# Transformer layer with three attention kinds and a squared-ReLU MLP

A Trainium2 kernel in Tile, and a series of changes to it. Each change is traced through the code, then its result is given.

The kernel projects 512 tokens of width 2048, runs gated linear attention in four chunks, causal attention with a forget bias and attention over a memory, then applies the gates, the output projection and the MLP. Large products split each float32 operand into a float32r `hi` and `lo` and add three matmuls per step in a PSUM bank (`mm3`). The output and MLP products use a seven-product block scheme in `multiply`, whose left operands stay in `left` and whose right operands are formed from `wr` tiles and split into `wm` tiles. Results pass through "st" tiles of the pool `mp` to DRAM or back into `left`. Tile orders all engines and DMAs from the accesses of each tile, and pools opened after `att.close()` and `ws.close()` reuse the attention phase's SBUF.

## The inputs

The reference program's inputs, by name, type and shape:

~~~text
x: float32 [1, 512, 2048]
mem: float32 [1, 256, 2048]
attn_norm_g: float32 [2048]
w_in: float32 [2048, 6164]
gla_a_w2: float32 [16, 512]
gla_a_b: float32 [512]
fox_f_b: float32 [4]
fox_q_norm_g: float32 [128]
fox_k_norm_g: float32 [128]
mem_norm_g: float32 [2048]
w_mem_kv: float32 [2048, 1024]
mem_q_norm_g: float32 [128]
mem_k_norm_g: float32 [128]
out_norm_g: float32 [2048]
w_out: float32 [2048, 2048]
mlp_norm_g: float32 [2048]
w_up: float32 [2048, 8192]
w_down: float32 [8192, 2048]
~~~

## The kernel

This version passes the check below.

~~~python
from contextlib import ExitStack
import concourse.bass as bass
import concourse.tile as tile
from concourse import mybir
from concourse.masks import make_identity
from concourse._compat import with_exitstack
F32 = mybir.dt.float32
FR = mybir.dt.float32r
I32 = mybir.dt.int32
AF = mybir.ActivationFunctionType
ALU = mybir.AluOpType
AX = mybir.AxisListType
S = 512
D = 2048
NT = S // 128
NK = D // 128
M = 256
MT = M // 128
DFF = 4 * D
NCH = DFF // 2048
NG = DFF // 1024
FENCE = 224
SCRATCH = 2048
STAGES = 7
A11, A12, A22, S1, S2, S3, S4 = range(7)
OPERAND = {1: A11, 2: A12, 3: S4, 4: A22, 5: S1, 6: S2, 7: S3}
EPS = 1e-6
GH, DK, DV = 8, 64, 128
FH = 4
MH = 4
FOX_SCALE = 128.0 ** -0.5
NEG = -1e30
AHEAD = 3000
GLA_AHEAD = 300
GROUPS = ["gq", "gk", "gv0", "gv1", "gg0", "gg1", "fq", "fk", "fv", "fg", "mq", "mg"]
@with_exitstack
def hybrid_layer(
    ctx: ExitStack,
    tc: tile.TileContext,
    xT: bass.AP,
    x: bass.AP,
    memT: bass.AP,
    w_in: bass.AP,
    w_small: bass.AP,
    w_mem: bass.AP,
    w_out: bass.AP,
    w_up: bass.AP,
    w_down: bass.AP,
    w2b: bass.AP,
    cols: bass.AP,
    f_b: bass.AP,
    out: bass.AP,
):
    nc = tc.nc
    V, A, G, T = nc.vector, nc.scalar, nc.gpsimd, nc.tensor
    const = ctx.enter_context(tc.tile_pool(name="const", bufs=1))
    dram = ctx.enter_context(tc.tile_pool(name="dram", bufs=1, space=bass.MemoryType.DRAM))
    big = ctx.enter_context(tc.tile_pool(name="big", bufs=4))
    ws = ctx.enter_context(ExitStack())
    act = ws.enter_context(tc.tile_pool(name="act", bufs=NK))
    wp = ws.enter_context(tc.tile_pool(name="wp", bufs=2))
    att = ctx.enter_context(ExitStack())
    ac = att.enter_context(tc.tile_pool(name="ac", bufs=1, side="right"))
    pg = ctx.enter_context(tc.tile_pool(name="pg", bufs=4, space=bass.MemoryType.PSUM))
    pa = ctx.enter_context(tc.tile_pool(name="pa", bufs=4, space=bass.MemoryType.PSUM))
    A.preload_act_table_set("natural_log_exp_and_others")
    def gbank(name):
        return pg.tile([128, 512], F32, tag="g", name=name)
    def abank(name):
        return pa.tile([128, 512], F32, tag="a", name=name)
    colt = const.tile([128, 68], F32, name="colt")
    with tc.high_priority(offset=AHEAD):
        nc.sync.dma_start(colt, cols)
    g_attn, g_mem, g_out, g_mlp = (colt[:, 16 * i : 16 * i + 16] for i in range(4))
    g_fq, g_fk, g_mq, g_mk = (colt[:, 64 + i : 65 + i] for i in range(4))
    ident = const.tile([128, 128], F32, name="ident")
    make_identity(nc, ident)
    wide = ac.tile([128, S], F32, name="wide")
    G.memset(wide, 1.0)
    G.affine_select(wide[:, :128], wide[:, :128], [[1, 128]], ALU.is_ge, 0.0, base=0, channel_multiplier=-1)
    one_c = wide[:, S - 1 : S]
    tri16 = ac.tile([128, 128], F32, name="tri16")
    G.memset(tri16, 1.0 / 16)
    G.affine_select(tri16, tri16, [[1, 128]], ALU.is_ge, 0.0, base=0, channel_multiplier=-1)
    suf16 = ac.tile([128, 128], F32, name="suf16")
    G.memset(suf16, 1.0 / 16)
    G.affine_select(suf16, suf16, [[-1, 128]], ALU.is_gt, 0.0, base=0, channel_multiplier=1)
    cmask = ac.tile([128, S], mybir.dt.bfloat16, name="cmask")
    G.memset(cmask, 0.0)
    G.affine_select(
        cmask[:, S - 128 :], cmask[:, S - 128 :], [[-1, 128]], ALU.is_ge, NEG, base=0, channel_multiplier=1
    )
    rows_c = ac.tile([49, 512], F32, name="rows_c")
    rows_r_ = ac.tile([96 + FH, 512], FR, name="rows_r"); rows_r = rows_r_[64:, :]
    A.mul(rows_r, wide[64 : 96 + FH, :], 0.0)
    ch, cl = rows_r[:FH, :], rows_r[32:, :]
    pick = ac.tile([96 + FH, FH], F32, name="pick")
    V.tensor_add(pick[64:, :], ident[64 : 96 + FH, 64 : 64 + FH], ident[64 : 96 + FH, 96 : 96 + FH])
    negid_ = ac.tile([96 + FH, FH], FR, name="negid")
    negid = negid_[64:, :]
    A.mul(negid, pick[64:, :], -1.0)
    sel = ac.tile([128, 2], F32, name="sel")
    G.memset(sel, 0.0)
    G.memset(sel[0:64, 0:1], 1.0)
    G.memset(sel[64:128, 1:2], 1.0)
    LEVELS = [128, 64, 32, 16, 8, 4, 2]
    lmask = ac.tile([128, len(LEVELS), 64], F32, name="lmask")
    G.memset(lmask, 1.0)
    for li, B in enumerate(LEVELS):
        nb, hb = 128 // B, B // 2
        m = lmask[:, li, :]
        G.affine_select(m, m, [[-B, nb], [0, hb]], ALU.is_ge, 0.0, base=0, channel_multiplier=1)
        G.affine_select(m, m, [[B, nb], [0, hb]], ALU.is_gt, 0.0, base=hb, channel_multiplier=-1)
    fbt = const.tile([FH, 1], F32, name="fbt")
    nc.sync.dma_start(fbt, f_b)
    w2t = rows_c[32:49, :]
    nc.sync.dma_start(w2t, w2b)
    def bigt(shape, name, dt=F32):
        return big.tile(shape, dt, tag="big", name=name)
    def rsqrt(dst, ss, n, inv, name):
        s, y, z = (const.tile([128, n], F32, name=f"{v}_{name}", tag=f"rs_{v}{n}", bufs=2) for v in "syz")
        V.tensor_scalar(s, ss, inv, EPS, op0=ALU.mult, op1=ALU.add)
        A.activation(y, s, AF.Ln)
        A.activation(y, y, AF.Exp, scale=-0.5)
        V.tensor_mul(z, y, y)
        V.tensor_mul(z, z, s)
        V.tensor_scalar(z, z, -0.5, 1.5, op0=ALU.mult, op1=ALU.add)
        V.tensor_mul(dst, y, z)
    def wtile(src, name, n=1024, parts=1):
        with tc.high_priority(offset=AHEAD):
            raw = wp.tile([128, n], F32, tag="raw", name=f"raw_{name}", bufs=3)
            hi = wp.tile([128, n], FR, tag="hi", name=f"hi_{name}")
            lo = wp.tile([128, n], FR, tag="lo", name=f"lo_{name}")
            for i in range(parts):
                cs = slice(i * n // parts, (i + 1) * n // parts)
                nc.sync.dma_start(raw[:, cs], src[:, cs])
                A.copy(hi[:, cs], raw[:, cs])
                V.tensor_sub(lo[:, cs], raw[:, cs], hi[:, cs].bitcast(F32))
        return hi, lo
    def mm3(ps, ah, al, bh, bl, start, stop, on=False):
        T.matmul(ps, lhsT=ah, rhs=bh, start=start, stop=False, skip_group_check=on)
        T.matmul(ps, lhsT=ah, rhs=bl, start=False, stop=False, skip_group_check=on)
        T.matmul(ps, lhsT=al, rhs=bh, start=False, stop=stop, skip_group_check=on)
    def act_pair(name, n=512):
        hi = act.tile([128, n], FR, tag="ahi", name=f"ahi_{name}")
        lo = act.tile([128, n], FR, tag="alo", name=f"alo_{name}")
        return hi, lo
    def split_gain(src, gain, hi, lo):
        A.activation(hi, src, AF.Copy, scale=gain)
        V.scalar_tensor_tensor(lo, src, gain, hi.bitcast(F32), op0=ALU.mult, op1=ALU.subtract)
    tp = att.enter_context(tc.tile_pool(name="tp", bufs=2, side="right"))
    op = att.enter_context(tc.tile_pool(name="op", bufs=1, side="right"))
    TAGS = dict(ta=3, tb=2, tc=3, td=2, bT=1, eb=1, rbx=1)
    def tmp(name, tag, n=512, dt=F32):
        return tp.tile([128, n], dt, tag=tag, name=name, bufs=TAGS[tag])
    xh, xl = [], []
    xacc = tmp("xacc", "eb")
    def x_tile(k):
        if k == len(xh):
            with tc.high_priority(offset=AHEAD):
                raw = tmp(f"xraw_{k}", "ta")
                nc.sync.dma_start(raw, xT[k])
                hi, lo = act_pair(f"x{k}")
                split_gain(raw, g_attn[:, k : k + 1], hi, lo)
                add_squares(xacc, raw, k == 0, f"x{k}")
            xh.append(hi)
            xl.append(lo)
        return xh[k], xl[k]
    def add_squares(acc, raw, first, name):
        if first:
            A.activation(acc, raw, AF.Square)
        else:
            sq = tmp(f"sq_{name}", "tb", raw.shape[1])
            A.activation(sq, raw, AF.Square)
            V.tensor_add(acc, acc, sq)
    def token_rstd(acc, n, name):
        ss = abank(f"ss_{name}")
        for t in range(n):
            T.matmul(ss[:, t : t + 1], lhsT=acc[:, t * 128 : t * 128 + 128], rhs=one_c, start=True, stop=True)
        r = const.tile([128, n], F32, name=f"r_{name}")
        rsqrt(r, ss[:, :n], n, 1.0 / D, name)
        return r
    def head_rms(src, nh, name, hd=128):
        sq = tmp(f"sq_{name}", "tb", nh * hd)
        A.activation(sq, src, AF.Square)
        ss = tp.tile([128, nh], F32, tag="hss", name=f"hss_{name}")
        V.tensor_reduce(ss, sq.rearrange("p (h d) -> p h d", h=nh), AX.X, ALU.add)
        r = tp.tile([128, nh], F32, tag="hr", name=f"hr_{name}", bufs=4)
        rsqrt(r, ss, nh, 1.0 / hd, name)
        return r
    def normed_T(ps, rstd, gain, scale, dst, name, raw=None):
        raw = tmp(f"raw_{name}", "ta") if raw is None else raw
        with tc.high_priority(offset=AHEAD):
            if name[-1] in "02":
                A.activation(raw, ps, AF.Copy, scale=rstd)
            else:
                V.tensor_scalar(raw, ps, rstd, None, op0=ALU.mult)
        r = head_rms(raw, 4, name)
        nrm = tmp(f"nrm_{name}", "tc")
        V.tensor_mul(
            nrm.rearrange("p (h d) -> p h d", h=4),
            raw.rearrange("p (h d) -> p h d", h=4),
            r.unsqueeze(2).broadcast_to([128, 4, 128]),
        )
        tps = abank(f"tps_{name}")
        for h in range(4):
            T.transpose(tps[:, h * 128 : h * 128 + 128], nrm[:, h * 128 : h * 128 + 128], ident)
        V.tensor_scalar(
            dst, tps.rearrange("p (h t) -> p h t", h=4), gain, scale, op0=ALU.mult, op1=ALU.mult
        )
    def project(*groups, turned=False, first=False, bank=gbank):
        banks = [[(abank if i else bank)(f"{g}_{t}") for t in range(NT)] for i, g in enumerate(groups)]
        for kp in range(NK // 2):
            for ps, group in zip(banks, groups):
                wh, wl = wtile(w_in[GROUPS.index(group), kp], f"{group}{kp}", parts=2 if first and not kp else 1)
                for kk in range(2):
                    k = 2 * kp + kk
                    ah, al = x_tile(k)
                    for t in range(NT):
                        if turned:
                            cs = slice(kk * 512 + t * 128, kk * 512 + t * 128 + 128)
                            mm3(ps[t], wh[:, cs], wl[:, cs], ah, al, k == 0, k == NK - 1)
                        else:
                            cs = slice(kk * 512, kk * 512 + 512)
                            sl = slice(t * 128, t * 128 + 128)
                            mm3(ps[t], ah[:, sl], al[:, sl], wh[:, cs], wl[:, cs], k == 0, k == NK - 1)
        return [p for ps in banks for p in ps]
    def rs_x(t):
        return xrstd[:, t : t + 1]
    def heads4(ap):
        return ap.rearrange("p (h d) -> p h d", h=4)
    o = op.tile([128, NT, D], F32, name="o")
    def attend(n, logits, rowmax, v, dst, name):
        av = abank(f"av_{name}")
        sm = tp.tile([128, 4], F32, tag="sm", name=f"sm_{name}", bufs=2)
        nmx = tp.tile([128, 4], F32, tag="nmx", name=f"nmx_{name}", bufs=2)
        for h in range(4):
            lg = abank(f"lg_{name}_{h}")
            logits(h, lg)
            src = rowmax(h, lg, nmx[:, h : h + 1])
            p = tmp(f"p_{name}_{h}", "tb")
            A.activation(
                p[:, : n * 128], src[:, : n * 128], AF.Exp, bias=nmx[:, h : h + 1], accum_out=sm[:, h : h + 1]
            )
            pT = abank(f"pT_{name}_{h}")
            for s in range(n):
                T.transpose(pT[:, s * 128 : s * 128 + 128], p[:, s * 128 : s * 128 + 128], ident)
            pTs = tmp(f"pTs_{name}_{h}", "tc")
            A.copy(pTs[:, : n * 128], pT[:, : n * 128])
            for s in range(n):
                T.matmul(
                    av[:, h * 128 : h * 128 + 128], lhsT=pTs[:, s * 128 : s * 128 + 128], rhs=v(s, h),
                    start=s == 0, stop=s == n - 1,
                )
        rc = tp.tile([128, 4], F32, tag="rc", name=f"rc_{name}", bufs=2)
        V.reciprocal(rc, sm)
        V.tensor_mul(heads4(dst), heads4(av), rc.unsqueeze(2).broadcast_to([128, 4, 128]))
    kq = project("gk", "gq", turned=True, first=True)
    xrstd = token_rstd(xacc, NT, "x")
    kTs = bigt([128, NT, 512], "kTs")
    qTs = bigt([128, NT, 512], "qTs")
    for p in range(4):
        V.tensor_copy(kTs[:, :, p * 128 : p * 128 + 128], kq[p].rearrange("p (c t) -> p c t", c=NT))
        A.mul(qTs[:, :, p * 128 : p * 128 + 128], kq[4 + p].rearrange("p (c t) -> p c t", c=NT), DK ** -0.5)
    wsh, wsl = wtile(w_small, "small", NK * 48)
    wsh, wsl = (w.rearrange("p (k c) -> p k c", c=48) for w in (wsh, wsl))
    sps = abank("small")
    for k in range(NK):
        mm3(sps[:48, :], wsh[:, k, :], wsl[:, k, :], xh[k], xl[k], k == 0, k == NK - 1)
    def spread(r, dst, name):
        sp = abank(f"spread_{name}")
        for t in range(NT):
            dg = tmp(f"dg_{name}_{t}", "td", 128)
            V.tensor_scalar(dg, ident, r[:, t : t + 1], None, op0=ALU.mult)
            T.matmul(sp[:, t * 128 : t * 128 + 128], lhsT=wide[:, 128:256], rhs=dg, start=True, stop=True)
        V.tensor_copy(dst, sp)
    rbx = tmp("rbx", "rbx")
    spread(xrstd, rbx, "x")
    for p in range(4):
        for w in (kTs, qTs):
            wt = w[:, :, p * 128 : p * 128 + 128]
            V.tensor_mul(wt, wt, rbx.rearrange("p (c t) -> p c t", c=NT))
    def log_sigmoid(dst, z, e):
        n = z.shape[0]
        A.activation(e, z, AF.Abs)
        A.activation(e, e, AF.Exp, scale=-1.0)
        A.activation(e, e, AF.Ln, bias=one_c[:n, :])
        V.scalar_tensor_tensor(dst, z, 0.0, e, op0=ALU.min, op1=ALU.subtract)
    rows_v = ac.tile([49, S], F32, name="rows_v")
    cT, gaT = rows_v[:FH, :], rows_v[32:49, :]
    G.memset(gaT, 1.0)
    V.tensor_mul(gaT[:16, :], sps[32:48, :], rbx[32:48, :])
    lfT = tmp("lfT", "td")[:FH, :]
    lfe = tmp("lfe", "ta")[:FH, :]
    V.tensor_mul(lfT, sps[:FH, :], rbx[:FH, :])
    V.tensor_scalar(lfT, lfT, fbt, None, op0=ALU.add)
    log_sigmoid(lfT, lfT, lfe)
    lps = abank("lf")
    for t in range(NT):
        T.transpose(lps[:, t * FH : t * FH + FH], lfT[:, t * 128 : t * 128 + 128], ident[:FH, :FH])
    lf = ac.tile([128, NT * FH], F32, name="lf")
    V.tensor_copy(lf, lps[:, : NT * FH])
    cps = abank("cT")
    for t in range(NT):
        T.matmul(
            cps[:FH, t * 128 :], lhsT=lf[:, t * FH : t * FH + FH], rhs=wide[:, : S - t * 128],
            start=t == 0, stop=t == NT - 1,
        )
    V.tensor_copy(cT, cps[:FH, :])
    A.copy(ch, cT)
    V.tensor_sub(cl, cT, ch.bitcast(F32))
    for i in range(2):
        ps = project(f"gv{i}")
        for t in range(NT):
            A.activation(o[:, t, i * 512 : i * 512 + 512], ps[t], AF.Copy, scale=rs_x(t))
    sc = op.tile([128, GH, 128], F32, name="scores")
    G.memset(sc, 0.0)
    qls = [op.tile([128, 4, 2, 64], F32, name=f"ql{i}") for i in range(2)]
    for ql in qls:
        G.memset(ql, 0.0)
    state = tmp("state", "rbx")
    with tc.high_priority(offset=GLA_AHEAD):
        for c in range(NT):
            qT, kT = qTs[:, c, :], kTs[:, c, :]
            zps = abank(f"z_{c}")
            T.matmul(zps, lhsT=gaT[:, c * 128 : c * 128 + 128], rhs=w2t, start=True, stop=True)
            g = tmp(f"g_{c}", "td")
            log_sigmoid(g, zps, tmp(f"ge_{c}", "ta"))
            bps = abank(f"b_{c}")
            for p in range(4):
                T.matmul(
                    bps[:, p * 128 : p * 128 + 128], lhsT=g[:, p * 128 : p * 128 + 128], rhs=tri16,
                    start=True, stop=True,
                )
            bT = tmp(f"bT_{c}", "bT")
            A.copy(bT, bps)
            eb = tmp(f"eb_{c}", "eb")
            A.activation(eb, bps, AF.Exp)
            if c < NT - 1:
                lps = abank(f"bl_{c}")
                T.matmul(lps, lhsT=suf16, rhs=g, start=True, stop=True)
                kd = tmp(f"kd_{c}", "td")
                A.activation(kd, lps, AF.Exp)
                kps = abank(f"k_{c}")
                for p in range(4):
                    T.transpose(kps[:, p * 128 : p * 128 + 128], kT[:, p * 128 : p * 128 + 128], ident)
                V.tensor_mul(kd, kd, kps)
            for li, B in enumerate(LEVELS):
                nb, hb = 128 // B, B // 2
                name = f"{c}_{B}"
                bv = bT.rearrange("p (n b) -> p n b", b=B)
                ref = bv[:, :, hb - 1 : hb].broadcast_to([128, 4 * nb, hb])
                e = tmp(f"e_{name}", "ta")
                ev = e.rearrange("p (n b) -> p n b", b=B)
                V.tensor_sub(ev[:, :, :hb], ref, bv[:, :, :hb])
                V.tensor_sub(ev[:, :, hb:], bv[:, :, hb:], ref)
                A.activation(e, e, AF.Exp)
                ql = qls[li % 2]
                for s in range(2):
                    rows = slice(s * 64, s * 64 + 64)
                    V.tensor_mul(
                        ql[rows, :, s, :].rearrange("p h (n b) -> p h n b", b=hb),
                        qT[rows, :].rearrange("p (h n b) -> p h n b", h=4, b=B)[:, :, :, hb:],
                        e[rows, :].rearrange("p (h n b) -> p h n b", h=4, b=B)[:, :, :, hb:],
                    )
                V.tensor_mul(e, e, kT)
                lp = abank(f"lp_{name}")
                for p in range(4):
                    T.matmul(
                        lp[:, p * 128 : p * 128 + 128], lhsT=e[:, p * 128 : p * 128 + 128],
                        rhs=ql[:, p, :, :].rearrange("p s i -> p (s i)"), start=True, stop=True,
                    )
                V.copy_predicated(
                    sc.rearrange("p h (n b) -> p h n b", b=B)[:, :, :, hb:],
                    lmask[:, li, :].bitcast(I32).rearrange("p (n b) -> p n b", b=hb).unsqueeze(1)
                    .broadcast_to([128, GH, nb, hb]),
                    lp.rearrange("p (h n b) -> p h n b", h=GH, b=hb),
                )
            qk = tmp(f"qk_{c}", "ta")
            G.tensor_tensor(qk, qT, kT, op=ALU.mult)
            dps = abank(f"dg_{c}")
            for p in range(4):
                T.matmul(
                    dps[:, 2 * p : 2 * p + 2], lhsT=qk[:, p * 128 : p * 128 + 128], rhs=sel, start=True, stop=True
                )
            dg = tp.tile([128, GH], F32, tag="dg", name=f"dg_{c}")
            V.tensor_copy(dg, dps[:, :GH])
            if c:
                qe = tmp(f"qe_{c}", "tc")
                V.tensor_mul(qe, qT, eb)
            ops = [abank(f"o_{c}_{i}") for i in range(2)]
            for h in range(GH):
                p, s = h // 2, (h % 2) * 64
                dst = ops[h % 2][:, p * 128 : p * 128 + 128]
                if c:
                    T.matmul(
                        dst, lhsT=qe[s : s + 64, p * 128 : p * 128 + 128],
                        rhs=state[s : s + 64, p * 128 : p * 128 + 128], start=True, stop=False,
                    )
                T.matmul(dst, lhsT=sc[:, h, :], rhs=o[:, c, h * 128 : h * 128 + 128], start=c == 0, stop=True)
            if c < NT - 1:
                sps = abank(f"st_{c}")
                for h in range(GH):
                    p, s = h // 2, (h % 2) * 64
                    T.matmul(
                        sps[s : s + 64, p * 128 : p * 128 + 128], lhsT=kd[:, h * 64 : h * 64 + 64],
                        rhs=o[:, c, h * 128 : h * 128 + 128], start=True, stop=True,
                    )
                if c == 0:
                    V.tensor_copy(state, sps)
                else:
                    for p in range(4):
                        cs = slice(p * 128, p * 128 + 128)
                        V.scalar_tensor_tensor(
                            state[:, cs], state[:, cs], eb[:, p * 128 + 127 : p * 128 + 128], sps[:, cs],
                            op0=ALU.mult, op1=ALU.add,
                        )
            for h in range(GH):
                hc = o[:, c, h * 128 : h * 128 + 128]
                V.scalar_tensor_tensor(
                    hc, hc, dg[:, h : h + 1], ops[h % 2][:, (h // 2) * 128 : (h // 2) * 128 + 128],
                    op0=ALU.mult, op1=ALU.add,
                )
    fqT = bigt([128, 4, S], "fqT")
    ps = project("fq")
    for t in range(NT):
        normed_T(ps[t], rs_x(t), g_fq, FOX_SCALE, fqT[:, :, t * 128 : t * 128 + 128], f"fq{t}", o[:, t, 1024:1536])
    fkT = bigt([128, 4, S], "fkT")
    ps = project("fk")
    for t in range(NT):
        normed_T(ps[t], rs_x(t), g_fk, 1.0, fkT[:, :, t * 128 : t * 128 + 128], f"fk{t}", o[:, t, 1024:1536])
    ps = project("fv")
    for t in range(NT):
        A.activation(o[:, t, 1024:1536], ps[t], AF.Copy, scale=rs_x(t))
    for t in reversed(range(NT)):
        n = (t + 1) * 128
        def fox_logits(h, lg, t=t, n=n):
            T.matmul(
                lg[:, :n], lhsT=fqT[:, h, t * 128 : t * 128 + 128], rhs=fkT[:, h, :n], start=True, stop=False
            )
            T.matmul(
                lg[:, :n], lhsT=negid[:, h : h + 1].broadcast_to([32 + FH, 128]), rhs=rows_r[:, :n],
                start=False, stop=True,
            )
        def fox_max(h, lg, nmx, t=t, n=n):
            ls = tmp(f"ls_{t}_{h}", "ta")
            V.tensor_tensor_reduce(
                ls[:, :n], lg[:, :n], cmask[:, S - n :], 1.0, 0.0, ALU.add, ALU.max, accum_out=nmx
            )
            V.tensor_scalar(nmx, nmx, -1.0, None, op0=ALU.mult)
            return ls
        attend(
            t + 1, fox_logits, fox_max,
            lambda s, h: o[:, s, 1024 + h * 128 : 1024 + h * 128 + 128],
            o[:, t, 1024:1536], f"f{t}",
        )
    ps = project("mq")
    mqT = bigt([128, 4, S], "mqT")
    for t in range(NT):
        normed_T(ps[t], rs_x(t), g_mq, FOX_SCALE, mqT[:, :, t * 128 : t * 128 + 128], f"mq{t}", o[:, t, 1536:2048])
    mps = [[gbank(f"mkv_{m}_{n}") for n in range(2)] for m in range(MT)]
    macc = tmp("macc", "eb", M)
    for k in range(NK):
        with tc.high_priority(offset=AHEAD):
            mt = tmp(f"memT_{k}", "ta", M)
            nc.sync.dma_start(mt, memT[k])
            mh, ml = (tp.tile([128, M], FR, tag=f"mem{p}", name=f"mem{p}_{k}") for p in "hl")
            split_gain(mt, g_mem[:, k : k + 1], mh, ml)
            add_squares(macc, mt, k == 0, f"mem{k}")
        wh, wl = wtile(w_mem[k], f"mem{k}")
        for n in range(2):
            for m in range(MT):
                sl = slice(m * 128, m * 128 + 128)
                cs = slice(n * 512, n * 512 + 512)
                mm3(mps[m][n], mh[:, sl], ml[:, sl], wh[:, cs], wl[:, cs], k == 0, k == NK - 1)
    with tc.high_priority(offset=AHEAD):
        mrstd = token_rstd(macc, MT, "mem")
    mkv = bigt([128, 2, 1024], "mkv")
    mkT = mkv[:, 0, :].rearrange("p (h m) -> p h m", h=MH)
    mv = mkv[:, 1, :].rearrange("p (m c) -> p m c", m=MT)
    for m in range(MT):
        normed_T(mps[m][0], mrstd[:, m : m + 1], g_mk, 1.0, mkT[:, :, m * 128 : m * 128 + 128], f"mk{m}")
        with tc.high_priority(offset=AHEAD):
            A.activation(mv[:, m, :], mps[m][1], AF.Copy, scale=mrstd[:, m : m + 1])
    def mem_max(h, lg, nmx):
        V.tensor_reduce(nmx, lg[:, :M], AX.X, ALU.max, negate=True)
        return lg
    for t in range(NT):
        attend(
            MT,
            lambda h, lg, t=t: T.matmul(
                lg[:, :M], lhsT=mqT[:, h, t * 128 : t * 128 + 128], rhs=mkT[:, h, :], start=True, stop=True
            ),
            mem_max,
            lambda s, h: mv[:, s, h * 128 : h * 128 + 128],
            o[:, t, 1536:2048], f"m{t}",
        )
    left = {i: [bigt([128, 2048], f"left{i}{p}", FR) for p in "hl"] for i in (A11, S1)}
    out_op = {i: dram.tile([128, 2048], F32, name=f"oo_{i}") for i in range(7) if i not in left}
    def split_left(i, cs, src):
        hi, lo = (v[:, cs] for v in left[i])
        A.copy(hi, src)
        V.tensor_sub(lo, src, hi.bitcast(F32))
    def fetch(i, cs, src):
        nc.sync.dma_start(left[i][1][:, cs].bitcast(F32), src)
    def resplit(i, cs):
        split_left(i, cs, left[i][1][:, cs].bitcast(F32))
    def block_sums(a11, a12, a21, a22, temp):
        s1, s2, s4, s3 = (temp(v) for v in ("s1", "s2", "s4", "s3"))
        yield A11, a11
        V.tensor_add(s1, a21, a22)
        yield S1, s1
        V.tensor_sub(s2, s1, a11)
        yield S2, s2
        V.tensor_sub(s4, a12, s2)
        yield S4, s4
        V.tensor_sub(s3, a11, a21)
        yield S3, s3
        yield A12, a12
        yield A22, a22
    def halves(ap):
        return ap.rearrange("p (j t) -> p j t", j=2)
    rbg = tmp("rbg", "rbx")
    spread(xrstd, rbg, "g")
    gates = (("gg0", True), ("gg1", True), ("fg", False), ("mg", False))
    def turned_heads(n):
        ot = o[:, :, n * 512 : n * 512 + 512]
        for t in range(NT):
            r = head_rms(ot[:, t, :], 4, f"on_{n}_{t}")
            V.tensor_mul(heads4(ot[:, t, :]), heads4(ot[:, t, :]), r.unsqueeze(2).broadcast_to([128, 4, 128]))
        banks = [abank(f"ot_{n}_{i}") for i in range(4)]
        for i, tps in enumerate(banks):
            for t in range(NT):
                T.transpose(tps[:, t * 128 : t * 128 + 128], ot[:, t, i * 128 : i * 128 + 128], ident)
        for i, tps in enumerate(banks):
            A.activation(ot[:, i, :], tps, AF.Copy, scale=g_out[:, 4 * n + i : 4 * n + i + 1])
        return ot
    heads_of = {0: turned_heads(0)}
    for n, (group, silu) in enumerate(gates):
        if n < 3:
            heads_of[n + 1] = turned_heads(n + 1)
        ot = heads_of[n]
        ps = project(group, turned=True, bank=gbank if n < 3 else abank)
        for i in range(4):
            z = tmp(f"z_{group}_{i}", "ta")
            e = tmp(f"ee_{group}_{i}", "tc")
            V.tensor_mul(z, ps[i], rbg)
            log_sigmoid(e, z, e)
            A.activation(e, e, AF.Exp)
            if silu:
                V.tensor_mul(e, e, z)
            V.tensor_mul(ot[:, i, :], ot[:, i, :], e)
        def temp(v):
            return halves(tmp(f"{v}_{group}", "td" if v in ("s2", "s4") else "tb"))
        cs = slice(n * 512, n * 512 + 512)
        for i, src in block_sums(ot[:, :2, :256], ot[:, 2:, :256], ot[:, :2, 256:], ot[:, 2:, 256:], temp):
            if i in left:
                hi, lo = (halves(v[:, cs]) for v in left[i])
                A.copy(hi, src)
                V.tensor_sub(lo, src, hi.bitcast(F32))
            else:
                nc.gpsimd.dma_start(halves(out_op[i][:, cs]), src)
    att.close()
    ws.close()
    pad = ctx.enter_context(tc.tile_pool(name="pad", bufs=1, side="right"))
    fence = pad.tile([128, FENCE // 4], F32, name="fence")
    G.memset(fence, 0.0)
    ap = ctx.enter_context(tc.tile_pool(name="ap", bufs=1, side="right", reuse_waits="tile"))
    wm = ctx.enter_context(tc.tile_pool(name="wm", bufs=4, reuse_waits="tile"))
    wr = ctx.enter_context(tc.tile_pool(name="wr", bufs=6, reuse_waits="tile"))
    mp = ctx.enter_context(tc.tile_pool(name="mp", bufs=STAGES, reuse_waits="tile"))
    for i in (S2, S4, S3, A12, A22):
        left[i] = [ap.tile([128, 2048], FR, name=f"left{i}{p}") for p in "lh"][::-1]
    ssq = const.tile([128, NT, 4], F32, name="ssq")
    rstd = const.tile([128, NT], F32, name="rstd")
    hd = [[dram.tile([128, 2, 512], F32, name=f"hd_{r}_{n}") for n in range(4)] for r in range(2)]
    due = []
    def stage(name):
        return mp.tile([128, 1024], F32, tag="st", name=name)
    ORDER = (1, 5, 6, 3, 7, 2, 4)
    def multiply(name, src, after, inside=None, lead=False):
        def load(r, c, s):
            raw = wr.tile([128, 2048], F32, tag="raw", name=f"raw_{name}_{r}{c}{s}")
            nc.sync.dma_start(raw, src[s, r, c])
            return raw
        t, b12, b22, b21 = [], [], [], []
        def sub(dst, a, b, parts=(slice(0, 2048),)):
            for cs in parts:
                V.tensor_sub(dst[:, cs], a[:, cs], b[:, cs])
        def prepare(p, s):
            if p == 1:
                t.append(load(0, 0, s))
            elif p == 5:
                b12.append(load(0, 1, s))
                sub(t[s], b12[s], t[s], (slice(0, 1024),) if lead and s else (slice(0, 2048),))
            elif p == 6:
                b22.append(load(1, 1, s))
                sub(t[s], b22[s], t[s])
            elif p == 7:
                sub(b12[s], b22[s], b12[s])
            elif p == 2:
                b21.append(load(1, 0, s))
            elif p == 4:
                sub(t[s], b21[s], t[s])
        steps = [(p, q) for p in ORDER for q in range(4)]
        if lead:
            steps[:8] = [(1, 0), (1, 1), (1, 2), (5, 0), (5, 1), (5, 2), (1, 3), (5, 3)]
        chain = {}
        for p, q in steps:
            first = p in (1, 5, 2)
            if q == 0:
                with tc.high_priority(offset=AHEAD):
                    for s in range(2):
                        prepare(p, s)
                if first:
                    chain[p] = [(gbank if p == 1 else abank)(f"acc_{name}_{p}_{i}") for i in range(2)]
            acc = chain[p if first else 5 if p == 3 else 1]
            raw = {1: t, 5: t, 6: t, 4: t, 3: b22, 7: b12, 2: b21}[p][q // 2]
            with tc.high_priority(offset=AHEAD):
                if lead and (p, q) == (5, 3):
                    sub(raw, b12[1], raw, (slice(1024, 2048),))
                both = wm.tile([128, 2048], FR, tag="hl", name=f"hl_{name}_{p}{q}")
                hi, lo = both[:, :1024], both[:, 1024:]
                part = raw[:, q % 2 * 1024 : q % 2 * 1024 + 1024]
                A.copy(hi, part)
                V.tensor_sub(lo, part, hi.bitcast(F32))
            for u in range(2):
                for kk in range(2):
                    j = 2 * q + kk
                    ah, al = (a[:, j * 256 + u * 128 : j * 256 + u * 128 + 128] for a in left[OPERAND[p]])
                    cs = slice(kk * 512, kk * 512 + 512)
                    mm3(acc[u], ah, al, hi[:, cs], lo[:, cs], first and j == 0, j == 7, on=not first)
            if inside:
                inside(p, q)
            if q == 3:
                after(p, acc)
    tasks = []
    def renew(p, read=None):
        for f in [f for n, f in tasks if n == 0]:
            f()
        tasks[:] = [(n - 1, f) for n, f in tasks if n]
        if read:
            i = OPERAND[p]
            cs, src = read(i)
            tasks.append((0, lambda: fetch(i, cs, src)))
            for c0 in range(0, cs.stop, 1024):
                tasks.append((2, lambda c0=c0: resplit(i, slice(c0, c0 + 1024))))
    up_op = [dram.tile([128, 1024], F32, name=f"uo_{i}") for i in range(7)]
    later = []
    def out_pair(n):
        z, ht = {}, {}
        def block(r, c):
            with tc.high_priority(offset=300):
                v = stage(f"x_{n}_{r}{c}")
                nc.sync.dma_start(v.rearrange("p (t n) -> p t n", t=2), x[r, 2 * n + c])
            return v
        def after(p, acc):
            ready = due[:]
            due.clear()
            r, c = {1: (0, 0), 2: (0, 0), 6: (0, 1), 3: (0, 1), 5: (1, 1), 7: (1, 1), 4: (1, 0)}[p]
            if p in (1, 6, 5, 4):
                z[r, c] = block(r, c)
            for t in range(2):
                v = z[r, c][:, t * 512 : t * 512 + 512]
                V.tensor_add(v, v, acc[t])
            if p in (3, 7, 2, 4):
                due.append(lambda: finish(r, c))
            for f in ready:
                f()
            renew(p, (lambda i: (slice(0, 1024), up_op[i])) if n else None)
        def finish(r, c):
            v, b = z[r, c], 2 * n + c
            nc.gpsimd.dma_start(hd[r][b], v.rearrange("p (t n) -> p t n", t=2))
            ht[r, c] = stage(f"ht_{n}_{r}{c}")
            for t in range(2):
                A.activation(
                    ht[r, c][:, t * 512 : t * 512 + 512], v[:, t * 512 : t * 512 + 512], AF.Square,
                    accum_out=ssq[:, 2 * r + t, b : b + 1],
                )
            for w in range(2):
                tps = abank(f"ht_{n}_{r}{c}_{w}")
                for m in range(2):
                    for t in range(2):
                        at = t * 512 + (2 * w + m) * 128
                        T.transpose(tps[:, m * 256 + t * 128 : m * 256 + t * 128 + 128], v[:, at : at + 128], ident)
                for m in range(2):
                    k = 2 * w + m
                    A.activation(
                        ht[r, c][:, k * 256 : k * 256 + 256], tps[:, m * 256 : m * 256 + 256], AF.Copy,
                        scale=g_mlp[:, 4 * b + k : 4 * b + k + 1],
                    )
            if r:
                operands(2 * n + 1 - c, ht[0, c], ht[1, c])
        def operands(f, h0, h1):
            st = [stage(f"hs_{f}_{i}") for i in range(2)]
            temps = dict(s1=st[0][:, :512], s2=st[0][:, 512:], s4=st[1][:, :512], s3=st[1][:, 512:])
            cs = slice(f * 512, f * 512 + 512)
            for i, src in block_sums(h0[:, :512], h0[:, 512:], h1[:, :512], h1[:, 512:], temps.get):
                if not n:
                    nc.gpsimd.dma_start(up_op[i][:, cs], src)
                elif i in (A12, A22):
                    later.append(lambda i=i, src=src: split_left(i, cs, src))
                elif f == 3 and i in (A11, S1):
                    with tc.high_priority(offset=AHEAD):
                        split_left(i, cs, src)
                else:
                    split_left(i, cs, src)
        def inside(p, q):
            if (p, q) == (1, 1):
                rest()
        multiply(f"out{n}", w_out[n], after, inside, lead=not n)
    def rest():
        while due:
            due.pop(0)()
    for i in (S2, S4, S3, A12, A22):
        for cs in (slice(0, 1536), slice(1536, 2048)):
            fetch(i, cs, out_op[i][:, cs])
            resplit(i, cs)
    for n in range(2):
        out_pair(n)
    down_op = [[dram.tile([128, 2048], F32, name=f"op_{c}_{i}") for i in range(7)] for c in range(NCH)]
    def keep(c, i, half, tile):
        nc.gpsimd.dma_start(down_op[c][i][:, half * 1024 : half * 1024 + 1024], tile)
    def turned(z, name):
        u = stage(f"u_{name}")
        for t in range(2):
            tps = abank(f"ut_{name}_{t}")
            for m in range(4):
                T.transpose(tps[:, m * 128 : m * 128 + 128], z[:, t * 512 + m * 128 : t * 512 + m * 128 + 128], ident)
            A.activation(
                u.rearrange("p (m t) -> p m t", m=4)[:, :, t * 128 : t * 128 + 128],
                tps.rearrange("p (m t) -> p m t", m=4), AF.Square,
            )
        return u
    def read_down(c):
        return lambda i: (slice(0, 2048), down_op[c][i])
    def up(g):
        c, half = g // 2, g % 2
        z, a = {}, {}
        def relu(dst, src, row, t):
            A.activation(dst, src, AF.Relu, scale=rstd[:, 2 * row + t : 2 * row + t + 1])
        def a21():
            a[21] = turned(z[6], f"{g}_21")
        def a11():
            a[11] = turned(z[5], f"{g}_11")
            keep(c, A11, half, a[11])
            s3 = stage(f"s3_{g}")
            V.tensor_sub(s3, a[11], a[21])
            keep(c, S3, half, s3)
        def a22():
            a[22] = turned(z[1], f"{g}_22")
            keep(c, A22, half, a[22])
            V.tensor_add(a[21], a[21], a[22])
            keep(c, S1, half, a[21])
            s2 = stage(f"s2_{g}")
            V.tensor_sub(s2, a[21], a[11])
            a[2] = s2
            keep(c, S2, half, s2)
        def a12():
            a[12] = turned(z[4], f"{g}_12")
            keep(c, A12, half, a[12])
            s4 = stage(f"s4_{g}")
            V.tensor_sub(s4, a[12], a[2])
            keep(c, S4, half, s4)
        def after(p, acc):
            ready = due[:]
            due.clear()
            evict(p, acc)
            for f in ready:
                f()
            renew(p, read_down(0) if g == NG - 1 else None)
        def evict(p, acc):
            if p in (1, 5, 6):
                z[p] = stage(f"z{p}_{g}")
                for t in range(2):
                    A.copy(z[p][:, t * 512 : t * 512 + 512], acc[t])
                return
            if p == 4:
                z[4] = stage(f"z4_{g}")
                for t in range(2):
                    relu(z[4][:, t * 512 : t * 512 + 512], acc[t], 1, t)
            else:
                v, row = {3: (z[6], 0), 7: (z[5], 1), 2: (z[1], 0)}[p]
                for t in range(2):
                    vt = v[:, t * 512 : t * 512 + 512]
                    V.tensor_add(vt, vt, acc[t])
                    relu(vt, vt, row, t)
            due.append({3: a21, 7: a11, 2: a22, 4: a12}[p])
        def inside(p, q):
            if g:
                return
            if (p, q) == (1, 1):
                with tc.high_priority(offset=300):
                    rest()
                ss = const.tile([128, NT], F32, name="ss_h")
                V.tensor_reduce(ss, ssq, AX.X, ALU.add)
                rsqrt(rstd, ss, NT, 1.0 / D, "h")
            if (p, q) == (5, 3):
                for f in later:
                    f()
        multiply(f"up{g}", w_up[g], after, inside, lead=not g)
    def down(c, n):
        final = c == NCH - 1
        def after(p, acc):
            rest()
            evict(p, acc)
            renew(p, read_down(c + 1) if n and not final else None)
        def evict(p, acc):
            r, col = {1: (1, 0), 2: (1, 0), 6: (1, 1), 3: (1, 1), 7: (0, 1), 5: (0, 1), 4: (0, 0)}[p]
            dst = hd[r][2 * n + col]
            if not final or p in (1, 5, 6):
                st = stage(f"m{p}_{c}_{n}")
                for t in range(2):
                    A.copy(st[:, t * 512 : t * 512 + 512], acc[t])
                nc.gpsimd.dma_start(dst, st.rearrange("p (t n) -> p t n", t=2), accum_op=ALU.add)
            else:
                with tc.high_priority(offset=200):
                    st = stage(f"d{p}_{n}")
                    nc.sync.dma_start(st.rearrange("p (t n) -> p t n", t=2), dst)
                for t in range(2):
                    v = st[:, t * 512 : t * 512 + 512]
                    V.tensor_add(v, v, acc[t])
                    rows = slice(r * 256 + t * 128, r * 256 + t * 128 + 128)
                    nc.sync.dma_start(out[rows, (2 * n + col) * 512 : (2 * n + col) * 512 + 512], v)
        multiply(f"dn{c}_{n}", w_down[c, n], after)
    for g in range(NG):
        up(g)
    for c in range(NCH):
        for n in range(2):
            down(c, n)
def layout(inputs):
    import numpy as np
    a = {k: np.asarray(v) for k, v in inputs.items()}
    c = np.ascontiguousarray
    w = a["w_in"]
    starts = dict(gq=0, gk=512, gv0=1024, gv1=1536, gg0=2048, gg1=2560, fq=3088, fk=3600, fv=4112, fg=4624,
                  mq=5140, mg=5652)
    def pairs(m):
        return m.reshape(-1, 2, 128, 512).transpose(0, 2, 1, 3).reshape(-1, 128, 1024)
    small = np.concatenate([w[:, 5136:5140], np.zeros((D, 28), w.dtype), w[:, 3072:3088]], axis=1)
    wo = a["w_out"]
    x, mem = a["x"][0], a["mem"][0]
    cols = [a[n].reshape(16, 128).T for n in ("attn_norm_g", "mem_norm_g", "out_norm_g", "mlp_norm_g")]
    cols += [a[n].reshape(128, 1) for n in ("fox_q_norm_g", "fox_k_norm_g", "mem_q_norm_g", "mem_k_norm_g")]
    return {
        "xT": c(x.T).reshape(NK, 128, S),
        "x": c(x.reshape(2, 2, 128, 4, 512).transpose(0, 3, 2, 1, 4)),
        "memT": c(mem.T).reshape(NK, 128, M),
        "w_in": c(np.stack([pairs(w[:, starts[g] : starts[g] + 512]) for g in GROUPS])),
        "w_small": c(small.reshape(NK, 128, 48).transpose(1, 0, 2)).reshape(128, NK * 48),
        "w_mem": c(a["w_mem_kv"].reshape(NK, 128, 1024)),
        "w_out": c(
            wo.reshape(2, 2, 2, 2, 128, 2, 2, 512).transpose(5, 0, 2, 6, 4, 1, 3, 7)
        ).reshape(2, 2, 2, 2, 128, 2048),
        "w_up": c(
            a["w_up"].reshape(2, 2, 2, 2, 128, NG, 2, 512)[:, ::-1].transpose(5, 0, 2, 6, 4, 1, 3, 7)
        ).reshape(NG, 2, 2, 2, 128, 2048),
        "w_down": c(
            a["w_down"].reshape(NCH, 2, 2, 4, 128, 2, 2, 512)[:, :, ::-1].transpose(0, 5, 1, 2, 6, 4, 3, 7)
        ).reshape(NCH, 2, 2, 2, 2, 128, 2048),
        "w2b": c(np.concatenate([a["gla_a_w2"], a["gla_a_b"][None]], axis=0)),
        "cols": c(np.concatenate(cols, axis=1)),
        "f_b": c(a["fox_f_b"].reshape(FH, 1)),
    }
def kernel(**inputs):
    import numpy as _np
    import concourse.bacc as _bacc
    import concourse.tile as _tile
    from concourse import mybir as _mybir
    from concourse.bass_utils import run_bass_kernel_spmd as _run
    nc = _bacc.Bacc("TRN2", target_bir_lowering=False, num_devices=1, dynamic_dma_scratch_size=SCRATCH)
    arrays, args = {}, []
    for name, a in layout(inputs).items():
        arrays[f"in_{name}_dram"] = a
        args.append(nc.dram_tensor(f"in_{name}_dram", a.shape, _mybir.dt.from_np(a.dtype), kind="ExternalInput").ap())
    args.append(nc.dram_tensor("out_0_dram", (S, D), _mybir.dt.float32, kind="ExternalOutput").ap())
    with _tile.TileContext(nc) as tc:
        hybrid_layer(tc, *args)
    r = _run(nc, [arrays], core_ids=[0])
    return _np.ascontiguousarray(r.results[0]["out_0_dram"]).reshape(1, S, D)
~~~

## The check

Each version is built for the chip and then run in the instruction-level simulator with its race detector on. The run must end, and the outputs must be finite and agree with the reference within bounds. A version can fail by a data race (a PSUM bank conflict among them), a semaphore race, a deadlock, NaN or inf, wrong values, a read of memory that it has not written, or a refusal by the build. The simulator fills memory that was never written with NaN and refuses most reads of bytes that still belong to an earlier tile. Tile gives a tile its slot at its first write; tiles of one tag take their slots in the order in which the code first writes them, while other ready work may be reordered; a deadlock over slots is found when the kernel is built.

## Change 1, to the kernel above

~~~diff
--- before.py
+++ after.py
@@ -21,7 +21,7 @@
 NG = DFF // 1024
 FENCE = 224
 SCRATCH = 2048
-STAGES = 7
+STAGES = 6
 A11, A12, A22, S1, S2, S3, S4 = range(7)
 OPERAND = {1: A11, 2: A12, 3: S4, 4: A22, 5: S1, 6: S2, 7: S3}
 EPS = 1e-6
@@ -56,6 +56,7 @@
     const = ctx.enter_context(tc.tile_pool(name="const", bufs=1))
     dram = ctx.enter_context(tc.tile_pool(name="dram", bufs=1, space=bass.MemoryType.DRAM))
     big = ctx.enter_context(tc.tile_pool(name="big", bufs=4))
+    third = ctx.enter_context(tc.tile_pool(name="third", bufs=1))
     ws = ctx.enter_context(ExitStack())
     act = ws.enter_context(tc.tile_pool(name="act", bufs=NK))
     wp = ws.enter_context(tc.tile_pool(name="wp", bufs=2))
@@ -91,14 +92,13 @@
         cmask[:, S - 128 :], cmask[:, S - 128 :], [[-1, 128]], ALU.is_ge, NEG, base=0, channel_multiplier=1
     )
     rows_c = ac.tile([49, 512], F32, name="rows_c")
-    rows_r_ = ac.tile([96 + FH, 512], FR, name="rows_r"); rows_r = rows_r_[64:, :]
-    A.mul(rows_r, wide[64 : 96 + FH, :], 0.0)
+    rows_r = ac.tile([32 + FH, 512], FR, name="rows_r")
+    A.mul(rows_r, wide[: 32 + FH, :], 0.0)
     ch, cl = rows_r[:FH, :], rows_r[32:, :]
-    pick = ac.tile([96 + FH, FH], F32, name="pick")
-    V.tensor_add(pick[64:, :], ident[64 : 96 + FH, 64 : 64 + FH], ident[64 : 96 + FH, 96 : 96 + FH])
-    negid_ = ac.tile([96 + FH, FH], FR, name="negid")
-    negid = negid_[64:, :]
-    A.mul(negid, pick[64:, :], -1.0)
+    pick = ac.tile([32 + FH, FH], F32, name="pick")
+    V.tensor_add(pick, ident[: 32 + FH, :FH], ident[: 32 + FH, 32 : 32 + FH])
+    negid = ac.tile([32 + FH, FH], FR, name="negid")
+    A.mul(negid, pick, -1.0)
     sel = ac.tile([128, 2], F32, name="sel")
     G.memset(sel, 0.0)
     G.memset(sel[0:64, 0:1], 1.0)
~~~

The change lowers STAGES from 7 to 6, opens a pool third that holds no tile, and moves rows_r, pick and negid from partitions 64-99 to partitions 0-35. Two things are to be checked: whether six "st" slots let every stage tile be written without waiting on a tile released only later, and whether negid and rows_r still pair ch and cl by partition in fox_logits.

`later` keeps slices of all four ht tiles of `out_pair(1)` until step (5, 3) of `up(0)`. Before that, `rest()` at step (1, 1) writes ht_10 and two hs tiles. At the first write to the second of these, `V.tensor_sub(s4, a12, s2)`, every x tile has its store, Square and transposes on earlier lines, so four ht and two hs tiles are held: six. z1 follows at (1, 3), after `split_left` has read the hs tiles, making five. Earlier, in both `out_pair` calls, at most five are held. Inside `up` the count peaks at five: z1, u_21, u_11, z4, u_22. Each awaited slot is freed by earlier lines, so six slots admit every write.

`third` has no tile and takes no bytes. `pick` has a one in column h at rows h and 32 + h; `negid` negates it. `ch` is rows 0-3 and `cl` rows 32-35, and `A.mul(rows_r, wide[: 32 + FH, :], 0.0)` leaves rows 4-31 zero. Both matmul operands start at partition 0 with 36 rows, so head h receives -(ch + cl).

Verdict: it passes the check.

Result: the version passed the check.

## Change 2, on top of change 1

~~~diff
--- before.py
+++ after.py
@@ -21,7 +21,7 @@
 NG = DFF // 1024
 FENCE = 224
 SCRATCH = 2048
-STAGES = 6
+STAGES = 7
 A11, A12, A22, S1, S2, S3, S4 = range(7)
 OPERAND = {1: A11, 2: A12, 3: S4, 4: A22, 5: S1, 6: S2, 7: S3}
 EPS = 1e-6
@@ -56,7 +56,6 @@
     const = ctx.enter_context(tc.tile_pool(name="const", bufs=1))
     dram = ctx.enter_context(tc.tile_pool(name="dram", bufs=1, space=bass.MemoryType.DRAM))
     big = ctx.enter_context(tc.tile_pool(name="big", bufs=4))
-    third = ctx.enter_context(tc.tile_pool(name="third", bufs=1))
     ws = ctx.enter_context(ExitStack())
     act = ws.enter_context(tc.tile_pool(name="act", bufs=NK))
     wp = ws.enter_context(tc.tile_pool(name="wp", bufs=2))
~~~

The change sets STAGES back to 7 and removes the pool third, while rows_r, pick and negid stay on partitions 0-35. Two things are to be checked: whether the pools opened after att.close() and ws.close() fit in SBUF with seven "st" slots, and whether the product of negid and rows_r in fox_logits equals minus the sum of ch and cl.

The Trainium skill's SBUF page gives 224 KiB a partition, and the kernel sets a 2 KiB DMA scratch, which leaves 222. Late in the kernel `big` holds 4 x 8 = 32 KiB, `ap` ten tiles of 8 = 80, `wm` 4 x 8 = 32, `wr` 6 x 8 = 48 and `mp` 7 x 4 = 28. That is 220 KiB. In the remaining 2048 bytes `fence` takes 224 and the printed tiles of `const`, padded to 32 bytes, take 1408. Seven slots fit, and removing `third`, which held no tile, frees nothing that is needed.

`negid` is -1 in column h at rows h and 32 + h and 0 in its other 34 rows. `rows_r` carries `ch` in rows 0-3 and `cl` in rows 32-35, with zeros written to rows 4-31 by `A.mul`. The second matmul contracts these 36 rows from partition 0 in both operands, so every key column receives -ch[h] - cl[h]. Since `V.tensor_sub(cl, cT, ch.bitcast(F32))` forms `cl`, that is the negated sum.

Verdict: it passes the check.

Result: the version passed the check.

## Change 3, to the kernel above

~~~diff
--- before.py
+++ after.py
@@ -575,14 +575,20 @@
     rstd = const.tile([128, NT], F32, name="rstd")
     hd = [[dram.tile([128, 2, 512], F32, name=f"hd_{r}_{n}") for n in range(4)] for r in range(2)]
     due = []
+    turns = dict(group=0, hl=0)
     def stage(name):
         return mp.tile([128, 1024], F32, tag="st", name=name)
     ORDER = (1, 5, 6, 3, 7, 2, 4)
+    def urgent():
+        return tc.high_priority(offset=2 * AHEAD)
     def multiply(name, src, after, inside=None, lead=False):
         def load(r, c, s):
-            raw = wr.tile([128, 2048], F32, tag="raw", name=f"raw_{name}_{r}{c}{s}")
+            slot = {(0, 0): 0, (0, 1): 1, (1, 1): 2, (1, 0): 2}[r, c] + group
+            raw = wr.tile([128, 2048], F32, tag=f"raw{slot % 3}{s}", name=f"raw_{name}_{r}{c}{s}")
             nc.sync.dma_start(raw, src[s, r, c])
             return raw
+        group = turns["group"]
+        turns["group"] += 1
         t, b12, b22, b21 = [], [], [], []
         def sub(dst, a, b, parts=(slice(0, 2048),)):
             for cs in parts:
@@ -619,7 +625,8 @@
             with tc.high_priority(offset=AHEAD):
                 if lead and (p, q) == (5, 3):
                     sub(raw, b12[1], raw, (slice(1024, 2048),))
-                both = wm.tile([128, 2048], FR, tag="hl", name=f"hl_{name}_{p}{q}")
+                both = wm.tile([128, 2048], FR, tag=f"hl{turns['hl'] % 4}", name=f"hl_{name}_{p}{q}")
+                turns["hl"] += 1
                 hi, lo = both[:, :1024], both[:, 1024:]
                 part = raw[:, q % 2 * 1024 : q % 2 * 1024 + 1024]
                 A.copy(hi, part)
~~~

The change gives the raw tiles of multiply six rotating tags and the hl tiles four, using counters in turns, and defines an unused helper urgent. Two things are to be checked: whether each raw tag comes round only to a tile whose remaining reads can finish first, and whether wr and wm, with their bufs applied to each tag, fit in SBUF beside the other pools.

Each `multiply` loads four blocks for s = 0 and 1, and `slot % 3` plus s picks one of six tags. Within a group only (1, 1) and (1, 0) share a tag: `b22` has its last read in `sub(b12[s], b22[s], b12[s])` for p = 7, and `b21` is loaded for p = 2, later in `ORDER`. The next group's (0, 0) takes the tag of `b12`, last read in the steps of p = 7. The rotation comes round only to tiles whose reads stand on earlier lines.

A pool's bufs count for every tag whose tiles pass no bufs of their own. `wm` has bufs=4 and now four tags, hl0 to hl3, each tile 2048 floats or 8 KiB: 4 x 4 x 8 = 128 KiB. Of 224 KiB, 2 go to the DMA scratch, 32 to `big` and 80 to the ten `ap` tiles. That leaves 110, from which `const` and `fence` are also taken, so 128 does not fit. `wr` is a second fault, 6 x 6 x 8 = 288 KiB, more than the whole SBUF. `wm` is opened one line before `wr`, so the build stops at `wm`.

Verdict: the build refuses it.

Result: the version was refused by the build.

~~~text
ValueError: Not enough space for pool "wm" with 128 kb per partition, max_allocated=0 in MemoryType.SB. There was 108.25 kb per partition left
  Pool allocated at kernel.py:569
  line 885, in kernel: hybrid_layer(tc, *args)
~~~

## Change 4, to the kernel above

~~~diff
--- before.py
+++ after.py
@@ -21,7 +21,7 @@
 NG = DFF // 1024
 FENCE = 224
 SCRATCH = 2048
-STAGES = 7
+STAGES = 6
 A11, A12, A22, S1, S2, S3, S4 = range(7)
 OPERAND = {1: A11, 2: A12, 3: S4, 4: A22, 5: S1, 6: S2, 7: S3}
 EPS = 1e-6
@@ -56,6 +56,7 @@
     const = ctx.enter_context(tc.tile_pool(name="const", bufs=1))
     dram = ctx.enter_context(tc.tile_pool(name="dram", bufs=1, space=bass.MemoryType.DRAM))
     big = ctx.enter_context(tc.tile_pool(name="big", bufs=4))
+    third = ctx.enter_context(tc.tile_pool(name="third", bufs=1))
     ws = ctx.enter_context(ExitStack())
     act = ws.enter_context(tc.tile_pool(name="act", bufs=NK))
     wp = ws.enter_context(tc.tile_pool(name="wp", bufs=2))
@@ -90,7 +91,7 @@
     G.affine_select(
         cmask[:, S - 128 :], cmask[:, S - 128 :], [[-1, 128]], ALU.is_ge, NEG, base=0, channel_multiplier=1
     )
-    rows_c = ac.tile([49, 512], F32, name="rows_c")
+    rows_c = ac.tile([96 + FH, 512], F32, name="rows_c")
     rows_r_ = ac.tile([96 + FH, 512], FR, name="rows_r"); rows_r = rows_r_[64:, :]
     A.mul(rows_r, wide[64 : 96 + FH, :], 0.0)
     ch, cl = rows_r[:FH, :], rows_r[32:, :]
~~~

The change lowers STAGES from 7 to 6, opens a pool third that holds no tile, and makes rows_c 96 + FH partitions tall. Two things are to be checked: whether the rows of rows_c outside w2t are never read unwritten, and whether six "st" slots suffice for the stage tiles that out_pair, later and up hold at once.

`rows_c` now spans 100 partitions, and its reader is the z matmul with `rhs=w2t`, rows 32-48. The DMA from `w2b` writes exactly these 17 rows by 512 columns, and Tile orders the matmul behind it. The rows outside `w2t` do not enter the contraction, which pairs the rows of `w2t` with the 17 rows of `gaT`. A row is still 2 KiB, and `third` has no tile, so neither costs SBUF.

`out_pair(1)` holds at most five tiles up to ht_10: ht_01, ht_11, ht_00, x_10 and ht_10. x_10 is read for the last time by the transposes of `finish`, before `operands` writes two hs tiles. Four ht tiles, kept by `later` for A12 and A22, and two hs make six. `split_left` then frees the hs tiles, z1 of `up(0)` makes five, and step (5, 3) frees the ht tiles. In `up` the peak is five, when u_22 joins z1, u_21, u_11 and z4. No first write needs a seventh slot, so each wait ends on a line already reached.

Verdict: it passes the check.

Result: the version passed the check.
